# A change to a kernel

A Trainium2 kernel in raw Bass. Each change is traced through the code before it is run; then its result is given, and at the end why.

## The inputs

From the reference program:

~~~python
D_MODEL = 1024
BATCH = 1
SEQ = 512
DEPTH = 2
DEC_BATCH = 8
DEC_SEQ = 8
PAST_LEN = 4096
PAGE_SIZE = 128
N_MIXERS = 2
N_MLSTM = (DEPTH + 1) // 2
N_S5 = DEPTH // 2
M_HEADS = 8
QK_DIM = D_MODEL // 2
V_DIM = D_MODEL
DK = QK_DIM // M_HEADS
DV = V_DIM // M_HEADS
MLSTM_CHUNK = 64
IN_COLS = 2 * QK_DIM + 2 * V_DIM + 2 * M_HEADS
S5_GROUP = 16
S5_GROUPS = D_MODEL // S5_GROUP
S5_STATE = 64
DT_MIN = 0.001
DT_MAX = 0.1
D_FF = 4 * D_MODEL
EPS = 1e-6
kernel_name = "mlstm_s5_hybrid_decode_step"
~~~

The reference program's inputs, by name, type and shape:

~~~text
x_prompt: float32 [1, 512, 1024]
x_sample: float32 [8, 8, 1024]
state_mlstm_C: float32 [1, 8, 8, 64, 128]
state_mlstm_n: float32 [1, 8, 8, 64]
state_mlstm_m: float32 [1, 8, 8]
state_s5_re: float32 [1, 8, 64, 64]
state_s5_im: float32 [1, 8, 64, 64]
norm_mix_g: float32 [2, 1024]
norm_ffn_g: float32 [2, 1024]
norm_final_g: float32 [1024]
mlstm_w_in: float32 [1, 1024, 3088]
mlstm_b_i: float32 [1, 8]
mlstm_b_f: float32 [1, 8]
mlstm_head_norm_g: float32 [1, 1024]
mlstm_w_out: float32 [1, 1024, 1024]
s5_lambda_re: float32 [1, 64, 64]
s5_lambda_im: float32 [1, 64, 64]
s5_log_dt: float32 [1, 64]
s5_b_re: float32 [1, 64, 64, 16]
s5_b_im: float32 [1, 64, 64, 16]
s5_c_re: float32 [1, 64, 16, 64]
s5_c_im: float32 [1, 64, 16, 64]
s5_d: float32 [1, 1024]
s5_w_glu: float32 [1, 1024, 2048]
ffn_w_up: float32 [2, 1024, 4096]
ffn_w_down: float32 [2, 4096, 1024]
~~~

## The kernel

This version passes the check below. Parts that the changes do not touch are left out, as marked.

~~~python
from contextlib import ExitStack
import numpy as np
import concourse.bass as bass
from concourse import mybir
ALU = mybir.AluOpType
ACT = mybir.ActivationFunctionType
F32 = mybir.dt.float32
F32R = mybir.dt.float32r
P = 128
D = 1024
KT = D // P
B = 8
T = 8
TS = B * T
L = 512
N = TS + L
HN = N // 2
COLS = N // T
NB = L // P
H = 8
DK = 64
DV = 128
E1 = DV + 1
GATE_ROW = 96 + 16
FF = 4
G = 64
GC = 16
SP = 64
GP = G // 2
EPS = 1e-6
PAD = (T - 1) * GC
TAPS = PAD + T * GC
TWO_PI_HI = 6.28125
TWO_PI_LO = 0.0019353071795864769
MAGIC = 12582912.0
I_QKVO = 1
I_OUT = 25
I_FFN = (33, 113)
I_GLU = 97
HID0 = (8, 48)
N_SLABS = 177
V_MIX0, V_MIX1, V_FFN0, V_FFN1, V_FIN, V_HEAD, V_SKIP = range(7)
def build(nc, x_prompt, x_sample, st_C, st_n, st_m, st_re, st_im, g_mix, g_ffn, g_fin, w_in, b_i, b_f,
          g_head, w_out, lam_re, lam_im, log_dt, b_re, b_im, c_re, c_im, s5_d, w_glu, w_up, w_down,
          y_prompt, y_sample, p_C, p_n, p_m, p_re, p_im, s_C, s_n, s_m, s_re, s_im):
    d_taps = nc.dram_tensor("d_taps", (D, TAPS), F32, kind="Internal").ap()
    d_ub = nc.dram_tensor("d_ub", (H, L), F32, kind="Internal").ap()
    d_u = nc.dram_tensor("d_u", (D, T, COLS), F32, kind="Internal").ap()
    d_y = nc.dram_tensor("d_y", (D, T, COLS), F32, kind="Internal").ap()
# ... lines 50 to 54 left out
    ctx = ExitStack()
    with ctx:
        def sb(name, shape, dt=F32, stack=None):
            return (stack or ctx).enter_context(nc.sbuf_tensor(name, shape, dt))
# ... lines 59 to 62 left out
        R = sb("R", [P, N])
# ... lines 64 to 83 left out
            late = sb("late", [P, 2, KT, N], stack=late_taps)
# ... lines 85 to 92 left out
        with ExitStack() as mixer:
# ... lines 94 to 100 left out
            OT = sb("OT", [P, 5, E1], stack=mixer)
# ... lines 102 to 105 left out
            CP = sb("CP", [DK, 2, DV], stack=mixer)
            TK = sb("TK", [P, 5, P], stack=mixer)
            EX = sb("EX", [P, 5, 96], stack=mixer)
            SEL = sb("SEL", [8, H, P], stack=mixer)
            Msk = sb("Msk", [TS, TS], stack=mixer)
            MB = sb("MB", [TS, B], stack=mixer)
            st5 = sb("st5", [P, 8, 5], stack=mixer)
            Is = sb("Is", [TS, E1], stack=mixer)
        with ExitStack() as s5_mem:
            EC = sb("EC", [P, GP, SP], stack=s5_mem)
            ES = sb("ES", [P, GP, SP], stack=s5_mem)
            bb = sb("bb", [P, 2, GP, GC], stack=s5_mem)
            PW = sb("PW", [P, 3, T + 1, GP], stack=s5_mem)
            CA = sb("CA", [P, 2, GP, T + 1, GC], stack=s5_mem)
            CT = CA[:].rearrange("p r g j c -> p (r g j c)")
# ... lines 121 to 133 left out
            with ExitStack() as s5_run:
                GS = sb("GS", [P, 2, 4, T * GC], stack=s5_run)
# ... lines 136 to 143 left out
                sbuf = sb("sbuf", [P, N], stack=glu_mem)
                tb2 = sb("tb2", [P, N], stack=glu_mem)
                ys = sb("ys", [TS, D], stack=glu_mem)
        E = qkvo[:, 16 - KT:16, :].rearrange("p a n -> p (a n)")[:, 0:2688].rearrange("p (s n) -> p s n", s=2)
# ... lines 148 to 152 left out
            Cst = sb("Cst", [P, 2, 4, E1], stack=att)
        with ExitStack() as s5_a:
            U2 = sb("U2", [P, G, COLS], stack=s5_a)
            with ExitStack() as un_mem:
                unat = sb("unat", [P, 6, N], stack=un_mem)
                GT0 = sb("GT0", [P, 8, P], stack=un_mem)
        GT = (GT0[:], unat[:, 2:4].rearrange("p a n -> p (a n)")[:, 0:8 * P].rearrange("p (g m) -> p g m", g=8))
        hN = unat[:, 4, 0:2 * B * GP].rearrange("p (r b g) -> p r b g", r=2, b=B)
        yv = (acc[:], sqb[:])
        taps_of = [late[:, k % 2, k - k % 2:k - k % 2 + 2].rearrange("p a n -> p (a n)")[:, 0:8 * P]
                   .rearrange("p (g m) -> p g m", g=8) for k in range(KT)]
        gains_by = (cT[:].rearrange("p r (q j) c -> p r q (j c)", q=4), GS[:])
        with ExitStack() as taps_mem:
            bblk = sb("bblk", [P, 2, GP, 2, GC], stack=taps_mem)
            ktap = sb("ktap", [P, KT, TAPS], stack=taps_mem)
        with ExitStack() as fin_mem:
            xf = sb("xf", [P, KT, N], stack=fin_mem)
            ybuf = sb("ybuf", [P, NB, D], stack=fin_mem)
        finished = [ys] + [ybuf[:, i] for i in range(NB)]
        ps = ctx.enter_context(nc.psum_tensor("ps", [P, 8, 512], F32))
        def halves(ap):
            return ap.rearrange("p (n c) -> p n c", n=2)
        def steps(ap):
            return ap.rearrange("p (t b) -> p b t", t=T)
        def blocks(ap):
            return ap.rearrange("p (b t) -> p b t", t=T)
        def slab_ps(s):
            return ps[:, 2 * s:2 * s + 2, 0:HN]
        def sems(names):
            return [ctx.enter_context(nc.semaphore(n)) for n in names.split()]
# ... lines 183 to 192 left out
        (scaled, squared, hhi_done, hid_ready) = sems(
            "scaled squared hhi_done hid_ready")
        (gate_pe, gate_act, am_ready, q4_clear, q4_ready, m_ready, dec_rhs, tk_pe, ex_ready) = sems(
            "gate_pe gate_act am_ready q4_clear q4_ready m_ready dec_rhs tk_pe ex_ready")
        (att_const, kv_done, kv_act, kv_dve, osig_act, osig_ready, us_done, us_arg, us_exp, es_ready) = sems(
            "att_const kv_done kv_act kv_dve osig_act osig_ready us_done us_arg us_exp es_ready")
        (ub_out, s_done, exp_done, p_done, p_masked) = sems(
            "ub_out s_done exp_done p_done p_masked")
        (qblk_ready, ncol_ready, pv_done, ot_act, ot_ready, ssq_done, ms_ready, rstd_ready, htok_ready,
         ht_done, hf_ready) = sems(
            "qblk_ready ncol_ready pv_done ot_act ot_ready ssq_done ms_ready rstd_ready htok_ready ht_done "
            "hf_ready")
        (kws_ready, upa_done, upb_done, cb_done, c_new, n_pe, n_rows) = sems(
            "kws_ready upa_done upb_done cb_done c_new n_pe n_rows")
        (bb_done, pool_pre, taps_done, kt_act, taps_set, taps_out, h0_act) = sems(
            "bb_done pool_pre taps_done kt_act taps_set taps_out h0_act")
        (u_ready, u_out, row_sel, r2_pe, r2_act, r2_ready, un_ready) = sems(
            "u_ready u_out row_sel r2_pe r2_act r2_ready un_ready")
        (s5_set, gs_ready, gt_done, gt_ready, v_done, h_ready, cols_ready, hst_ready, sy_done, yev_ready, gel_done) = sems(
            "s5_set gs_ready gt_done gt_ready v_done h_ready cols_ready hst_ready sy_done yev_ready gel_done")
        (ssend_pe, ssend_rows, sig_done, glu_done) = sems(
            "ssend_pe ssend_rows sig_done glu_done")
        (fin_pe, fin_act, fin_ready, xf_ready, yt_done, y_act, y_dve, y_out, out_done) = sems(
            "fin_pe fin_act fin_ready xf_ready yt_done y_act y_dve y_out out_done")
        ub_in, raw_in, ps_free, c_in, c_out, u2_in, y2_out = (
            [ctx.enter_context(nc.semaphore(f"{n}{s}")) for s in range(2)]
            for n in ("ub_in", "raw_in", "ps_free", "c_in", "c_out", "u2_in", "y2_out"))
        mt_in, yn_in = ([ctx.enter_context(nc.semaphore(f"{n}{k}")) for k in range(KT)] for n in ("mt_in", "yn_in"))
        class Steps:
            def __init__(self, eng, own):
                self.eng, self.own, self.n = eng, own, 0
            def link(self, ins):
                self.n += 1
                ins.then_inc(self.own, 1)
                self.eng.wait_ge(self.own, self.n)
        def load_slab(sp, base, j, src):
            s = base % 2
            if base >= 2:
                sp.wait_ge(w_ready, base - 1 + 2 * j)
            sp.dma_start(raw[:, s], src).then_inc(raw_in[s], 16)
        def split_hi(act, base, j):
            s = base % 2
            if base >= 2:
                act.wait_ge(slab_done, base - 1 + 2 * j)
            act.wait_ge(raw_in[s], 16 * (base // 2 + 1) + 16 * j)
            nc.scalar.activation(whi[:, s], raw[:, s], ACT.Copy).then_inc(whi_done, 1)
        def split_lo(dve, base, j):
            s = base % 2
            dve.wait_ge(whi_done, base + 1 + 2 * j)
            nc.vector.tensor_tensor(wlo[:, s], raw[:, s], whi[:, s].bitcast(F32),
                                    ALU.subtract).then_inc(w_ready, 1)
        def product(pe, base, j, rhs, ready=None, ks=range(KT)):
            s = base % 2
            hi, lo = rhs
            if 0 in ks:
                pe.wait_ge(w_ready, base + 1 + 2 * j)
                if base >= 2:
                    pe.wait_ge(ps_free[s], base // 2 + j)
            for k in ks:
                if ready:
                    pe.wait_ge(ready[0], ready[1] + k + 1)
                for n, (w, a) in enumerate(((whi, hi), (whi, lo), (wlo, hi))):
                    for c in range(2):
                        last = nc.tensor.matmul(ps[:, 2 * s + c, 0:HN], w[:, s, k, :],
                                                a[:, k, c * HN:(c + 1) * HN],
                                                start=(k == 0 and n == 0), stop=(k == KT - 1 and n == 2))
            if KT - 1 in ks:
                last.then_inc(slab_done, 1)
        def stats(pe, stage):
            pe.wait_ge(acc_done, ACC0[stage + 1])
            for c in range(2):
                last = nc.tensor.matmul(ps[:, 4 + c, 0:HN], ones[:], acc[:, c * HN:(c + 1) * HN],
                                        start=True, stop=True)
            last.then_inc(stat_done, 1)
        def rms(act, n):
            act.wait_ge(stat_done, n + 1)
            nc.scalar.activation(halves(R[:]), ps[:, 4:6, 0:HN], ACT.Sqrt, bias=eps[:, 0:1],
                                 scale=1.0 / D).then_inc(rms_done, 1)
        def inv_rms(dve, n):
            dve.wait_ge(rms_done, n + 1)
            nc.vector.reciprocal(R[:], R[:]).then_inc(R_ready, 1)
            dve.wait_ge(R_ready, n + 1)
        def gain(v, k):
            return vec[:, v, k:k + 1] if isinstance(k, int) else vec[:, v, bass.ds(k, 1)]
        def tile(a, k):
            return a[:, k] if isinstance(k, int) else a[:, bass.ds(k, 1), :].rearrange("p a n -> p (a n)")
        X_SLABS = {1: (I_OUT, 1), 2: (I_FFN[0] + 56, 1), 3: (I_GLU + 1, 2), 4: (I_FFN[1] + 56, 1)}
        def wait_x(eng, stage, q, j=0):
            if stage == 0:
                eng.wait_ge(x_ready, q + 1)
            else:
                base, step = X_SLABS[stage]
                base += step * q
                eng.wait_ge(ps_free[base % 2], base // 2 + 1 + step * j)
        def prep_hi(act, q, j, stage, n, v):
            wait_x(act, stage, q, j)
            k = q + 2 * j
            nc.scalar.activation(tile(xg_hi, k), tile(x, k), ACT.Identity,
                                 scale=gain(v, k)).then_inc(xhi_done, 1)
        def prep_lo(dve, k, n, v):
            dve.wait_ge(xhi_done, KT * n + 1 + k)
            nc.vector.scalar_tensor_tensor(tile(xg_lo, k), tile(x, k), gain(v, k), tile(xg_hi, k).bitcast(F32),
                                           ALU.mult, ALU.subtract).then_inc(xg_ready, 1)
        sq0 = (sqb[:], qkvo[:, 23])
        ACC0 = (0, 8, 16, 23, 31, 38)
        def square_sums(pool, stage):
# ... lines 299 to 302 left out
            for k in range(1, ACC0[stage + 1] - n0):
                pool.wait_ge(acc_done, n0 + k)
                if stage:
# ... lines 306 to 308 left out
                    sq = sqb[:]
                else:
                    pool.wait_ge(sq0_done, k)
                    sq = sq0[k % 2]
                nc.gpsimd.tensor_tensor(acc[:], acc[:], sq, ALU.add).then_inc(acc_done, 1)
        def last_squares(dve, stage):
            wait_x(dve, stage, KT - 1)
            nc.vector.tensor_tensor(R[:], x[:, KT - 1], x[:, KT - 1], ALU.mult).then_inc(sq7_done, 1)
        GB = (6, 6, 2, 2, 2, 2, 2, 2)
        A2 = ps[:, 0].rearrange("p (r q c) -> p r q c", r=2, q=4)
        R2P = ps[:, 1, 0:COLS]
        GELUS = {6: (0, 1), 7: (2, 3), 8: (4, 5), 9: (6,), 10: (7,)}
        GELU_LOS = {7: (0, 1), 8: (2, 3), 9: (4, 5), 10: (6, 7)}
        YB = (0, 2, 6, 0, 2)
        OFF = [0, 512, 1024, 896]
        block = ctx.enter_context(nc.Block())
        @block.sync
        def _(sp):
            sp.dma_start(xtok[0:TS, 0, :], x_sample.rearrange("b t d -> (b t) d")).then_inc(x_in, 16)
            for i in range(NB):
                sp.dma_start(xtok[:, 1 + i, :], x_prompt[0, i * P:(i + 1) * P, :]).then_inc(x_in, 16)
            load_slab(sp, 0, 0, slab_in[:, :, 24 * P + 16 - P:24 * P + 16])
            load_slab(sp, 1, 0, slab_in[:, :, 0:P])
# ... lines 332 to 349 left out
            sp.dma_start(d_ub, qkvo[0:8, 24, TS:N]).then_inc(ub_out, 16)
            def load_u_row(h):
                if h < 2:
                    sp.wait_ge(ub_out, 16)
                    sp.wait_ge(acc_done, ACC0[1])
                else:
                    sp.wait_ge(exp_done, h - 1)
                sp.dma_start(Ub[h % 2], d_ub[h:h + 1, :].to_broadcast([P, L])).then_inc(ub_in[h % 2], 16)
# ... lines 358 to 363 left out
            def load_state(h):
                s = h % 2
                if h < 2:
                    sp.wait_ge(slab_done, 25)
                else:
                    sp.wait_ge(c_out[s], 16 * 3 * (h // 2) - 16)
                for b2 in range(2):
                    sp.dma_start(Cst[b2 * DK:(b2 + 1) * DK, s, :, 0:DV],
                                 st_C[0, b2::2, h].rearrange("b d e -> d b e")).then_inc(c_in[s], 16)
            load_state(0)
            load_state(1)
            sp.wait_ge(m_ready, 1)
            with nc.allow_non_contiguous_dma(reason="72 numbers"):
                sp.dma_start(s_m[0].rearrange("b h -> h b"), gs[:, MPT:MPT + B]).then_inc(out_done, 16)
                sp.dma_start(p_m[0].rearrange("b h -> h b"), gs[:, MPT + B:MPT + B + 1]).then_inc(out_done, 16)
            for h in range(H):
                s = h % 2
                sp.wait_ge(c_new, h + 1)
                for b2 in range(2):
                    sp.dma_start(s_C[0, b2::2, h].rearrange("b d e -> d b e"),
                                 Cst[b2 * DK:(b2 + 1) * DK, s, :, 0:DV]).then_inc(c_out[s], 16)
                if h + 2 < H:
                    load_state(h + 2)
                    load_u_row(h + 2)
                sp.dma_start(p_C[0, 0, h], CP[:, s, :]).then_inc(c_out[s], 16)
            sp.wait_ge(n_rows, 1)
            for b4 in range(4):
                for b2 in range(2):
                    sp.dma_start(s_n[0, 2 * b4 + b2], TK[b4 * 8:b4 * 8 + 8, 0, b2 * DK:(b2 + 1) * DK]).then_inc(out_done, 16)
            sp.dma_start(p_n[0, 0], TK[0:H, 1, 0:DK]).then_inc(out_done, 16)
            for c in range(4, KT):
                load_slab(sp, 25 + c, 0, slab_out[:, :, c * P:(c + 1) * P])
            def ffn_loads(l):
# ... lines 397 to 426 left out
            ffn_loads(0)
            def load_u(half):
                sp.wait_ge(u_out, 16 * (KT if half else 5))
                g = slice(half * G // 2, (half + 1) * G // 2)
                for i in range(T):
                    sp.dma_start(U2[i * GC:(i + 1) * GC, g, :],
                                 d_u.rearrange("(g c) t b -> t c g b", c=GC)[T - 1 - i, :, g]).then_inc(u2_in[half], 16)
            for k in range(KT):
                if k < 6:
                    load_slab(sp, I_FFN[0] + 58 + k, 0, slab_down[0][:, FF - 1, :, (k + 2) * P:(k + 3) * P])
                else:
                    load_slab(sp, I_GLU + k - 6, 0, slab_glu[:, :, D * (7 - k):D * (7 - k) + P])
                if k == 5:
                    sp.wait_ge(taps_out, 16)
                    load_u(0)
                sp.wait_ge(u_ready, k + 1)
                sp.dma_start(d_u[k * P:(k + 1) * P].rearrange("p t b -> p (t b)"), unat[:, k % 6]).then_inc(u_out, 16)
                if k == 3:
                    sp.wait_ge(taps_set, 1)
                    sp.dma_start(d_taps.rearrange("(k p) c -> p k c", p=P), ktap[:]).then_inc(taps_out, 16)
            def load_taps(k):
                for i in range(T):
                    sp.dma_start(taps_of[k][i * GC:(i + 1) * GC],
                                 d_taps[k * P:(k + 1) * P, i * GC:i * GC + P].rearrange("(g c) m -> c g m", c=GC)).then_inc(mt_in[k], 16)
            sp.wait_ge(slab_done, I_GLU)
            load_taps(0)
            load_taps(1)
            load_u(1)
            load_taps(2)
            load_taps(3)
            groups = ((0, 1), (2, 3), (4,), (5,), (6,), (7,))
            def fetch_y(n):
                sp.wait_ge(y2_out[n % 2], 16 * T * (n // 2 + 1))
                for k in groups[n]:
                    sp.dma_start(late[:, 0, k], d_y[k * P:(k + 1) * P].rearrange("p t b -> p (t b)")).then_inc(yn_in[k], 16)
            for n, group in enumerate(groups):
                for k in group:
                    if k + 4 < KT:
                        load_taps(k + 4)
                if n == 4:
                    for i in range(2):
                        load_slab(sp, I_GLU + 2 + i, 0, slab_glu[:, :, P + D * (1 - i):2 * P + D * (1 - i)])
                first, last = group[0], group[-1]
                sp.wait_ge(yev_ready, last + 1)
                for i in range(T):
                    sp.dma_start(d_y[first * P:(last + 1) * P].rearrange("(g c) t b -> t c g b", c=GC)[i],
                                 U2[i * GC:(i + 1) * GC, 8 * first:8 * last + 8, :]).then_inc(y2_out[n % 2], 16)
                fetch_y(n)
            sp.wait_ge(ssend_rows, 1)
            for hf in range(2):
                for ri, a in enumerate((s_re, s_im)):
                    sp.dma_start(a[0].rearrange("b (a g) p -> (b a) (g p)", g=2)[hf * P:(hf + 1) * P],
                                 srow[:, 2 * ri + hf, :]).then_inc(out_done, 16)
            for ri, a in enumerate((p_re, p_im)):
                sp.dma_start(a[0, 0].rearrange("(a g) p -> a (g p)", g=2), prow[ri * GP:(ri + 1) * GP, :]).then_inc(out_done, 16)
            with sp.Fori(0, 6) as j:
# ... lines 483 to 495 left out
        def _(pool):
# ... lines 497 to 530 left out
            def mask(h):
                e = E[:, h % 2]
                pool.wait_ge(p_done, h + 1)
                for j in range(NB):
                    blk = e[:, OFF[j]:OFF[j] + P]
                    last = nc.gpsimd.affine_select(out=blk, in_=blk, compare_op=ALU.is_ge, fill=0.0, base=0,
                                                   pattern=[[1, P]], channel_multiplier=-1)
                last.then_inc(p_masked, 1)
            def n_column(h):
                pool.wait_ge(c_in[h % 2], 32 * (h // 2 + 1))
                nc.gpsimd.tensor_copy(Cst[:, h % 2, :, DV], nT[:].rearrange("p (b h) -> p b h", b=4)[:, :, h]).then_inc(ncol_ready, 1)
# ... lines 542 to 544 left out
            def sample_queries(h):
                if h:
                    pool.wait_ge(pv_done, h)
                hp = h % 2 * DK
                for b2 in range(2):
                    last = nc.gpsimd.tensor_copy(
                        Qblk[b2 * DK:(b2 + 1) * DK, :].rearrange("p (b c) -> p b c", b=4)[:, :, b2 * T:(b2 + 1) * T],
                        qkvo[hp:hp + DK, h // 2, 0:TS].rearrange("p (b a t) -> p b a t", a=2, t=T)[:, :, b2, :])
                    if not b2:
                        own.link(last)
                last.then_inc(qblk_ready, 1)
                pool.wait_ge(qblk_ready, h + 1)
            def keys(h):
                s = h % 2
                if h >= 2:
                    pool.wait_ge(upb_done, h - 1)
                kc = slice(h % 2 * DK, (h % 2 + 1) * DK)
                own.link(nc.gpsimd.tensor_tensor(Kws[0:TS, s, 0, :], Ktok[0:TS, 0, h // 2, kc],
                                                 EX[0:TS, 0, h:h + 1].to_broadcast([TS, DK]), ALU.mult))
                own.link(nc.gpsimd.tensor_tensor(Kws[:, s, 1:5, :], Ktok[:, 1:5, h // 2, kc],
                                                 EX[:, 1:5, h:h + 1].to_broadcast([P, NB, DK]), ALU.mult))
                nc.gpsimd.tensor_tensor(Kblk[:, s], Kws[0:TS, s, 0, :].unsqueeze(1).to_broadcast([TS, B, DK]),
                                        MB[:].unsqueeze(2).to_broadcast([TS, B, DK]), ALU.mult).then_inc(kws_ready, 1)
# ... lines 568 to 585 left out
            def cmul(out_re, out_im, a, b, tmp):
                t = nc.gpsimd.tensor_tensor
                t(tmp[0], a[0], b[0], ALU.mult)
                own.link(t(tmp[1], a[1], b[1], ALU.mult))
                own.link(t(out_re, tmp[0], tmp[1], ALU.subtract))
                t(tmp[0], a[0], b[1], ALU.mult)
                own.link(t(tmp[1], a[1], b[0], ALU.mult))
                own.link(t(out_im, tmp[0], tmp[1], ALU.add))
            pool.wait_ge(out_done, 16 * 11)
            for s in range(2):
                pool.wait_ge(c_out[s], 16 * 3 * 4)
            pool.wait_ge(hid_ready, 8)
            one = lambda n, w: s5s[:, n, :].unsqueeze(2).to_broadcast([P, GP, w])
            nc.gpsimd.tensor_copy(EC[:, :, 0], s5s[:, COS8, :])
# ... lines 600 to 661 left out
            pool.wait_ge(bb_done, 1)
            pool.wait_ge(hid_ready, HID0[0] + 32)
            gains(1)
            gains(2)
# ... lines 666 to 668 left out
            own.link(nc.gpsimd.memset(rowsel, 0.0))
            nc.gpsimd.memset(rowsel[:, 7 * GC:8 * GC], 1.0).then_inc(row_sel, 1)
            square_sums(pool, 2)
            pool.wait_ge(r2_pe, 1)
            own.link(nc.gpsimd.memset(Hst[:, :, :, :, B:B + 1], 0.0))
            nc.gpsimd.memset(rho[:, :, :, 0:1], 0.0).then_inc(s5_set, 1)
# ... lines 675 to 692 left out
        def _(act):
# ... lines 694 to 763 left out
            def exps(h):
                e = E[:, h % 2]
                act.wait_ge(ub_in[h % 2], 16 * (h // 2 + 1))
                if h >= 2:
                    act.wait_ge(pv_done, h - 1)
                for j in range(NB):
                    w = L - j * P
                    last = nc.scalar.activation(e[:, OFF[j]:OFF[j] + w], Ub[h % 2][:, j * P:L], ACT.Exp, bias=TK[:, 1 + j, h:h + 1])
                last.then_inc(exp_done, 1)
            def head_hi(h):
                act.wait_ge(hf_ready, h + 1)
                nc.scalar.activation(hid_hi[:, h], qkvo[:, 16 + h], ACT.Copy).then_inc(hhi_done, 1)
# ... lines 776 to 800 left out
            with act.Fori(0, 4) as j:
                for q in range(2):
                    split_hi(act, 27 + q, j)
                    prep_hi(act, q, j, 1, 1, V_FFN0)
            def up_act(base, j, e, n, first=False):
                s = base % 2
                act.wait_ge(slab_done, base + 1 + 2 * j)
                nc.scalar.activation(halves(rbuf[:]), slab_ps(s), ACT.Relu).then_inc(ps_free[s], 1)
                split_hi(act, base + 2, j)
                if first:
                    rms(act, 1 + n)
                act.wait_ge(scaled, 32 * n + 1 + e)
                nc.scalar.activation(qbuf[:], tbuf[:], ACT.Square).then_inc(squared, 1)
                act.wait_ge(squared, 32 * n + 1 + e)
                return nc.scalar.activation
            def gains_out(k):
                s = k % 2
                act.wait_ge(gt_done, k + 1)
                if k >= 2:
                    act.wait_ge(v_done, k - 1)
                elif k == 1:
                    act.wait_ge(u_out, 16 * 4)
                nc.scalar.activation(GT[s].rearrange("p (r q) c -> p r (q c)", r=2), ps[:, GB[k]:GB[k] + 2, :],
                                     ACT.Copy).then_inc(gt_ready, 1)
            def ffn_act(l):
                up, down = I_FFN[l], I_FFN[l] + 8
                def tile_up(base, j, e, k, first=False):
                    up_act(base, j, e, l, first)
                    nc.scalar.activation(tile(hid_hi, k), qbuf[:], ACT.Copy).then_inc(hhi_done, 1)
# ... lines 830 to 863 left out
            def gelu(k):
                act.wait_ge(yn_in[k], 16)
                act.wait_ge(hid_ready, HID0[1] - KT + max(k - 1, 0))
                nc.scalar.activation(blocks(yv[k % 2]), steps(late[:, 0, k]), ACT.Gelu_apprx_tanh).then_inc(gel_done, 1)
                act.wait_ge(gel_done, k + 1)
                nc.scalar.activation(hid_hi[:, k], yv[k % 2], ACT.Copy).then_inc(hhi_done, 1)
            act.wait_ge(r2_pe, 1)
            nc.scalar.activation(R2[:], ps[:, 6, 0:COLS], ACT.Sqrt, bias=eps[:, 0:1], scale=1.0 / D).then_inc(r2_act, 1)
            def columns(k):
                g, s = slice(4 * k, 4 * k + 4), k % 2
                if k >= 2:
                    act.wait_ge(hst_ready, k - 1)
                    nc.scalar.activation(hP[:, :, 4 * k - 8:4 * k - 4], Hst[:, s, :, :, COLS], ACT.Copy)
                nc.scalar.activation(rho[:, s, :, 1:SP], s5s[:, MAG8, g].unsqueeze(2).to_broadcast([P, 4, SP - 1]), ACT.Copy)
                if k >= 2:
                    act.wait_ge(sy_done, k - 1)
                nc.scalar.activation(Hst[:, s, :, :, 0:B], h0[:, :, :, g].rearrange("p r b g -> p r g b"),
                                     ACT.Copy).then_inc(cols_ready, 1)
# ... lines 882 to 886 left out
            for i in range(KT + 3):
                if 0 < i < KT - 1:
                    gains_out(i + 1)
                if 0 <= i - 1 < KT:
                    k = i - 1
                    act.wait_ge(sy_done, k + 1)
                    if k + 2 < KT:
                        columns(k + 2)
                    nc.scalar.activation(U2[:, 8 * k:8 * k + 8, :].rearrange("p (q a) b -> p a q b", a=2),
                                         ps[:, 6:8, 0:4 * COLS].rearrange("p a (q b) -> p a q b", q=4),
                                         ACT.Copy).then_inc(yev_ready, 1)
                if i == KT:
                    act.wait_ge(hst_ready, KT)
                    for k in range(KT - 2, KT):
                        last = nc.scalar.activation(hP[:, :, 4 * k:4 * k + 4], Hst[:, k % 2, :, :, COLS], ACT.Copy)
                    last.then_inc(cols_ready, 1)
                for k in GELUS.get(i, ()):
                    gelu(k)
            act.wait_ge(ssend_pe, 1)
            nc.scalar.activation(srow[:].rearrange("p a b -> p (a b)"), ps[:, 4, :], ACT.Copy)
            nc.scalar.activation(prow[:], ps[0:2 * GP, 5, 0:P], ACT.Copy).then_inc(ssend_rows, 1)
# ... lines 908 to 929 left out
        def _(dve):
            own = Steps(dve, dve_step)
            V = nc.vector
# ... lines 933 to 962 left out
            def scale_in(base, j, t):
                s = base % 2
                dve.wait_ge(slab_done, base + 1 + 2 * j)
                V.tensor_tensor(halves(tile(qkvo, t)), slab_ps(s), halves(R[:]), ALU.mult).then_inc(ps_free[s], 1)
# ... lines 967 to 973 left out
            def pair_in(j):
                for q in range(2):
                    scale_in(3 + q, j, 2 + q + 2 * j)
                    split_lo(dve, 5 + q, j)
# ... lines 978 to 1010 left out
            def c_columns(ri):
                dve.wait_ge(craw_pe, ri + 1)
                for g2 in range(2):
                    hf = slice(g2 * SP, (g2 + 1) * SP)
                    last = V.tensor_copy(cT[hf, ri], ps[hf, 6:8, :].rearrange("p b (q g c) -> p (b q) g c", g=2, c=GC)[:, :, g2, :])
                last.then_inc(craw_ready, 1)
# ... lines 1017 to 1072 left out
            def weights(h):
                e = E[:, h % 2]
                dve.wait_ge(exp_done, h + 1)
                dve.wait_ge(s_done, h + 1)
                flat = ps[:].rearrange("p b c -> p (b c)")
                V.scalar_tensor_tensor(e[:, 0:1280], flat[:, 512:1792], DK ** -0.5, e[:, 0:1280], ALU.mult, ALU.mult)
                V.scalar_tensor_tensor(e[0:TS, 1280:1344], flat[0:TS, 1792:1856], DK ** -0.5, Es[:, h * TS:(h + 1) * TS],
                                       ALU.mult, ALU.mult).then_inc(p_done, 1)
            def decayed(h, b4, new):
                c = Cst[:, h % 2, b4, :]
                return V.scalar_tensor_tensor(c, c, dcy[:, h, b4:b4 + 1], new, ALU.mult, ALU.add)
            def states_a(h):
                dve.wait_ge(upa_done, h + 1)
                for b4 in range(3):
                    last = decayed(h, b4, ps[:, 7, b4 * E1:(b4 + 1) * E1])
                own.link(last)
                dve.wait_ge(cb_done, h + 1)
                V.tensor_copy(nN[:, :, h], Cst[:, h % 2, :, DV]).then_inc(c_new, 1)
            def states_b(h):
                dve.wait_ge(upb_done, h + 1)
                if h >= 2:
                    dve.wait_ge(c_out[h % 2], 16 * 3 * (h // 2))
                V.tensor_copy(CP[:, h % 2, :], ps[0:DK, 4, E1:E1 + DV])
                V.tensor_copy(nP[:, h:h + 1], ps[0:DK, 4, E1 + DV:2 * E1])
                decayed(h, 3, ps[:, 4, 0:E1]).then_inc(cb_done, 1)
            def gated(h):
                dve.wait_ge(osig_ready, h + 1)
                dve.wait_ge(ht_done, h + 1)
                o = qkvo[:, 16 + h]
                V.scalar_tensor_tensor(o[:, TS:N], ps[:, 6, :], gain(V_HEAD, h), o[:, TS:N], ALU.mult, ALU.mult)
                V.scalar_tensor_tensor(o[:, 0:TS], ps[:, 7, 448:512], gain(V_HEAD, h), o[:, 0:TS], ALU.mult,
                                       ALU.mult).then_inc(hf_ready, 1)
            def gated_lo(h):
                dve.wait_ge(hhi_done, h + 1)
                V.tensor_tensor(hid_lo[:, h], qkvo[:, 16 + h], hid_hi[:, h].bitcast(F32), ALU.subtract).then_inc(hid_ready, 1)
            dve.wait_ge(us_done, 1)
            V.tensor_tensor(Es.rearrange("s (h t) -> s h t", h=H), ps[0:TS, 7, :].rearrange("s (h t) -> s h t", h=H),
                            TK[0:TS, 0, 0:H].unsqueeze(2).to_broadcast([TS, H, TS]), ALU.add).then_inc(us_arg, 1)
            dve.wait_ge(us_arg, 1)
            V.tensor_scalar(Es, Es, 0.0, None, ALU.min).then_inc(us_arg, 1)
            dve.wait_ge(es_ready, 1)
            weights(0)
            def head_norm(h):
                own.link(V.scalar_tensor_tensor(st5[:, 0, :], OT[:, :, DV], -1.0, OT[:, :, DV], ALU.mult, ALU.max))
                own.link(V.tensor_tensor(st5[:, 0, :], st5[:, 0, :], EX[:, :, 32 + h], ALU.max))
                own.link(V.reciprocal(st5[:, 1, :], st5[:, 0, :]))
                own.link(V.tensor_tensor(st5[:, 3, :], st5[:, 1, :], st5[:, 1, :], ALU.mult))
                dve.wait_ge(ssq_done, h + 1)
                own.link(V.tensor_tensor(st5[:, 3, :], st5[:, 3, :], st5[:, 2, :], ALU.mult))
                V.tensor_scalar(st5[:, 4, :], st5[:, 3, :], 1.0 / DV, EPS, ALU.mult, ALU.add).then_inc(ms_ready, 1)
            def normed(h):
                dve.wait_ge(rstd_ready, h + 1)
                own.link(V.tensor_tensor(st5[:, 7, :], st5[:, 5, :], st5[:, 1, :], ALU.mult))
                V.tensor_tensor(Htok[:], OT[:, :, 0:DV], st5[:, 7, :].unsqueeze(2).to_broadcast([P, 5, DV]),
                                ALU.mult).then_inc(htok_ready, 1)
# ... lines 1128 to 1144 left out
            def add_down(base, j, m):
                s = base % 2
                dve.wait_ge(slab_done, base + 1 + 2 * j)
                V.tensor_tensor(halves(tile(x, m)), halves(tile(x, m)), slab_ps(s), ALU.add).then_inc(ps_free[s], 1)
# ... lines 1149 to 1153 left out
            def ffn_dve(l):
                up, down = I_FFN[l], I_FFN[l] + 8
                def tile_up(base, j, e, k, first=False):
                    s = base % 2
                    if first:
                        split_lo(dve, base + 2, j)
                        inv_rms(dve, 1 + l)
                    dve.wait_ge(ps_free[s], base // 2 + 1 + j)
                    V.tensor_tensor(tbuf[:], rbuf[:], R[:], ALU.mult).then_inc(scaled, 1)
                    if not first:
                        split_lo(dve, base + 2, j)
                    dve.wait_ge(hhi_done, HID0[l] + 1 + e)
                    V.tensor_tensor(tile(hid_lo, k), qbuf[:], tile(hid_hi, k).bitcast(F32),
                                    ALU.subtract).then_inc(hid_ready, 1)
                for e in range(2):
                    tile_up(up + e, 0, e, e, e == 0)
# ... lines 1170 to 1180 left out
                if l == 0:
                    for k in range(KT):
# ... lines 1183 to 1188 left out
                        if k >= 6:
                            dve.wait_ge(u_out, 16 * (k - 5))
                        V.tensor_scalar(steps(unat[:, k % 6]), blocks(x[:, k]), gain(V_MIX1, k), None, ALU.mult).then_inc(u_ready, 1)
                        if k < 6:
                            split_lo(dve, down + 50 + k, 0)
# ... lines 1194 to 1200 left out
            ffn_dve(0)
            dve.wait_ge(r2_act, 1)
            V.reciprocal(R2P, R2[:]).then_inc(r2_ready, 1)
            dve.wait_ge(r2_ready, 1)
            def normalised(k):
                dve.wait_ge(u2_in[k // 4], 16 * T)
                u = U2[:, 8 * k:8 * k + 8, :]
                V.tensor_tensor(u, u, R2P.unsqueeze(1).to_broadcast([P, 8, COLS]), ALU.mult).then_inc(un_ready, 1)
            normalised(0)
            normalised(1)
            def states(k):
# ... lines 1212 to 1220 left out
                if k == 0:
                    dve.wait_ge(u_out, 16 * KT)
                V.tensor_copy(hN[:, :, :, g].rearrange("p r b g -> p r g b"), v[:, :, :, 0:B]).then_inc(h_ready, 1)
                dve.wait_ge(h_ready, k + 1)
# ... lines 1225 to 1228 left out
                own.link(V.tensor_tensor_scan(flat(A2[:, 0]), flat(rho[:, s]), flat(A2[:, 0]), 0.0, ALU.mult, ALU.add))
                own.link(V.tensor_tensor(rot[:], A2, c, ALU.mult))
                own.link(V.tensor_tensor(A2, A2, sn, ALU.mult))
                if k >= 2:
                    dve.wait_ge(sy_done, k - 1)
                V.tensor_tensor(Hst[:, s, 0, :, B + 1:], rot[:, 1], A2[:, 0], ALU.subtract)
                V.tensor_tensor(Hst[:, s, 1, :, B + 1:], rot[:, 0], A2[:, 1], ALU.add).then_inc(hst_ready, 1)
            def gelu_lo(k):
                dve.wait_ge(hhi_done, HID0[1] - KT + 1 + k)
                dve.wait_ge(sy_done, k - k % 2 + 2)
                V.tensor_tensor(hid_lo[:, k], yv[k % 2], hid_hi[:, k].bitcast(F32), ALU.subtract).then_inc(hid_ready, 1)
            dve.wait_ge(s5_set, 1)
            for i in range(KT + 3):
                if i < KT:
                    states(i)
                if i + 2 < KT:
                    normalised(i + 2)
                if i in (4, 5):
                    split_lo(dve, I_GLU + i - 4, 0)
# ... lines 1248 to 1269 left out
            for i in range(5):
                n = TS if i == 0 else P
                dve.wait_ge(yt_done, i + 1)
                V.tensor_scalar(finished[i][:, 512:1024], ps[0:n, YB[i] + 1, :], fin[0:n, i:i + 1], None, ALU.mult).then_inc(y_dve, 1)
        @block.tensor
        def _(pe):
# ... lines 1276 to 1305 left out
            def pair_in(j):
                for q in range(2):
                    product(pe, 3 + q, j, xg)
            def c_turn(ri):
                for k in range(KT):
                    last = nc.tensor.transpose(ps[:, 6 + k // 4, k % 4 * P:(k % 4 + 1) * P],
                                               craw[:, ri, k].rearrange("p a b -> p (a b)"), ident[:])
                last.then_inc(craw_pe, 1)
# ... lines 1314 to 1352 left out
            def scores(h):
                if h:
                    pe.wait_ge(p_done, h)
                hp = h % 2 * DK
                q, k = qkvo[hp:hp + DK, h // 2], qkvo[hp:hp + DK, 4 + h // 2]
                for j, (b, c) in enumerate(((1, 0), (2, 0), (3, 0), (2, 384))):
                    w = L - j * P
                    nc.tensor.matmul(ps[:, b, c:c + w], k[:, TS + j * P:TS + (j + 1) * P], q[:, TS + j * P:N],
                                     start=True, stop=True)
                nc.tensor.matmul(ps[0:TS, 3, 256:320], k[:, 0:TS], q[:, 0:TS], start=True, stop=True).then_inc(s_done, 1)
            def heads_out(h):
                pe.wait_ge(htok_ready, h + 1)
                pe.wait_ge(c_new, h + 1)
                if h:
                    pe.wait_ge(hf_ready, h)
                for i in range(NB):
                    nc.tensor.transpose(ps[:, 6, i * P:(i + 1) * P], Htok[:, 1 + i, :], ident[:])
                nc.tensor.transpose(ps[:, 7, 448:512], Htok[0:TS, 0, :], ident[0:TS, 0:TS]).then_inc(ht_done, 1)
# ... lines 1371 to 1388 left out
            def key_values(h, b4, out):
                return nc.tensor.matmul(out, Kblk[:, h % 2, 2 * b4:2 * b4 + 2, :].rearrange("s b d -> s (b d)"),
                                        Vtok[0:TS, 0, h, :], start=True, stop=True)
            def updates_a(h):
                pe.wait_ge(kws_ready, h + 1)
                if h:
                    pe.wait_ge(hf_ready, h)
                for b4 in range(3):
                    last = key_values(h, b4, ps[:, 7, b4 * E1:(b4 + 1) * E1])
                last.then_inc(upa_done, 1)
            def updates_b(h):
                pe.wait_ge(ot_act, h + 1)
                pe.wait_ge(kws_ready, h + 1)
                key_values(h, 3, ps[:, 4, 0:E1])
                for j in range(NB):
                    last = nc.tensor.matmul(ps[0:DK, 4, E1:2 * E1], Kws[:, h % 2, 1 + j, :], Vtok[:, 1 + j, h, :],
                                            start=(j == 0), stop=(j == NB - 1))
                last.then_inc(upb_done, 1)
# ... lines 1407 to 1412 left out
            for h in range(H + 1):
# ... lines 1414 to 1417 left out
                if h:
                    updates_a(h - 1)
                if h < H:
                    sums(h)
                else:
                    pe.wait_ge(p_done, H)
                    product(pe, I_OUT, 0, hid, (hid_ready, 0), range(KT - 1))
                if h:
                    heads_out(h - 1)
            product(pe, I_OUT + 1, 0, hid, None, range(KT - 1))
            pe.wait_ge(c_new, H)
            pe.wait_ge(hf_ready, H)
            nc.tensor.transpose(ps[0:32, 6, 256:384], nN[:].rearrange("p b h -> p (b h)"), ident[:])
            nc.tensor.transpose(ps[0:H, 7, 0:DK], nP[:], ident[0:DK, 0:DK]).then_inc(n_pe, 1)
            for i in range(2):
                product(pe, I_OUT + i, 0, hid, (hid_ready, 0), (KT - 1,))
            with pe.Fori(0, 3) as j:
                for q in range(2):
                    product(pe, 27 + q, j, hid)
            def taps():
                pe.wait_ge(bb_done, 1)
                pe.wait_ge(gt_ready, 1)
                for k in range(KT):
                    for q in range(4):
                        g = 4 * k + q
# ... lines 1443 to 1451 left out
            def gains_turn(k):
                pe.wait_ge(gs_ready, k + 1)
                if k == 1:
                    pe.wait_ge(kt_act, 2)
                elif k >= 2:
                    pe.wait_ge(gt_ready, k)
                for ri in range(2):
                    for q in range(4):
                        last = nc.tensor.transpose(ps[:, GB[k] + ri, q * P:(q + 1) * P], gains_by[k % 2][:, ri, q, :], ident[:])
                last.then_inc(gt_done, 1)
# ... lines 1462 to 1488 left out
            def block_sums(k):
                s = k % 2
                pe.wait_ge(gt_ready, k + 1)
                if k:
                    pe.wait_ge(h_ready, k)
                pe.wait_ge(un_ready, k + 1)
                for q in range(4):
                    for g2 in range(2):
                        hf = slice(g2 * SP, (g2 + 1) * SP)
                        for ri in range(2):
                            last = nc.tensor.matmul(ps[hf, 4 + ri, q * COLS:(q + 1) * COLS], GT[s][:, 4 * ri + q, hf],
                                                    U2[:, 8 * k + 2 * q + g2, :], start=True, stop=True)
                last.then_inc(v_done, 1)
            def answers(k):
                s = k % 2
                pe.wait_ge(hst_ready, k + 1)
                pe.wait_ge(cols_ready, k + 1)
                pe.wait_ge(mt_in[k], 16 * T)
                if k:
                    pe.wait_ge(yev_ready, k)
                for q in range(4):
                    o = [ps[:, 6 + g2, q * COLS:(q + 1) * COLS] for g2 in range(2)]
                    for g2 in range(2):
                        nc.tensor.matmul(o[g2], taps_of[k][:, 2 * q + g2, :], U2[:, 8 * k + 2 * q + g2, :], start=True, stop=False)
                    for ri in range(2):
                        for g2 in range(2):
                            st = slice(g2 * SP, (g2 + 1) * SP)
                            last = nc.tensor.matmul(o[g2], CA[st, ri, 4 * k + q, 1:T + 1, :].rearrange("p j c -> p (j c)"),
                                                    Hst[st, s, ri, q, 0:COLS], start=False, stop=(ri == 1))
                last.then_inc(sy_done, 1)
            pe.wait_ge(acc_done, ACC0[3])
            pe.wait_ge(row_sel, 1)
            pe.wait_ge(gt_ready, 2)
            for a in (acc, R):
                if a is R:
                    pe.wait_ge(sq7_done, 1)
                for i in range(T):
                    hf, c = slice(i // 4 * 64, i // 4 * 64 + 64), (7 - i % 4) * GC
                    last = nc.tensor.matmul(ps[hf, 6, 0:COLS], rowsel[:, c:c + 64], a[:, T - 1 - i::T],
                                            start=(i % 4 == 0 and a is acc), stop=(i % 4 == 3 and a is R))
            last.then_inc(r2_pe, 1)
            pe.wait_ge(ps_free[0], I_GLU // 2 + 1)
            pe.wait_ge(ps_free[1], I_GLU // 2)
            pe.wait_ge(h0_act, 1)
            pe.wait_ge(r2_act, 1)
            for i in range(KT + 1):
                if i < KT:
# ... lines 1536 to 1575 left out
_INS = ['x_prompt', 'x_sample', 'state_mlstm_C', 'state_mlstm_n', 'state_mlstm_m', 'state_s5_re', 'state_s5_im',
# ... lines 1577 to 1579 left out
_OUTS = [(1, L, D), (B, T, D), (1, 1, H, DK, DV), (1, 1, H, DK), (1, 1, H), (1, 1, G, SP), (1, 1, G, SP),
         (1, B, H, DK, DV), (1, B, H, DK), (1, B, H), (1, B, G, SP), (1, B, G, SP)]
def kernel(**inputs):
# ... lines 1583 to 1586 left out
    for name in _INS:
        a = np.ascontiguousarray(inputs[name])
        arrays[f"in_{name}"] = a
        args.append(nc.dram_tensor(f"in_{name}", a.shape, mybir.dt.from_np(a.dtype), kind="ExternalInput").ap())
    for i, shape in enumerate(_OUTS):
        args.append(nc.dram_tensor(f"out_{i}", shape, F32, kind="ExternalOutput").ap())
# ... lines 1593 to 1596 left out
~~~

## The check

Each version is built for the chip and then run in the instruction-level simulator with its race detector on. The run must end, and the outputs must be finite and agree with the reference within bounds. A version can fail by a data race, a semaphore race, a deadlock, NaN or inf, wrong values, a read of memory that it has not written, or a refusal by the build. The simulator fills memory that was never written with NaN and refuses most reads of bytes that still belong to an earlier tile. The race detector takes semaphore waits and drains, with what follows from them, as order. Queue order serves between TensorE's matmuls and transposes, except in the row-tile case below; on another engine it does not order a compute instruction's write after an earlier compute instruction's read, whatever the distance. It also counts as data races, when nothing orders them, two engines on one PSUM bank and 32-partition quadrant, reads included; two matmuls from different row tiles of one tiling mode into one bank and quadrant; and two Pool instructions in which different Q7 cores both read or both write the same 16 partitions, the cores being counted from each operand's start partition. A wait on an engine's compute instruction covers its earlier compute instructions. Most reads of SBUF or PSUM bytes last written under another tensor's name are refused, padding included.

## Change 1, to the kernel above

~~~diff
--- before.py
+++ after.py
@@ -159,8 +159,9 @@
         GT = (GT0[:], unat[:, 2:4].rearrange("p a n -> p (a n)")[:, 0:8 * P].rearrange("p (g m) -> p g m", g=8))
         hN = unat[:, 4, 0:2 * B * GP].rearrange("p (r b g) -> p r b g", r=2, b=B)
         yv = (acc[:], sqb[:])
-        taps_of = [late[:, k % 2, k - k % 2:k - k % 2 + 2].rearrange("p a n -> p (a n)")[:, 0:8 * P]
-                   .rearrange("p (g m) -> p g m", g=8) for k in range(KT)]
+        taps_pair = [late[:, j // 2, 4 * (j % 2):4 * (j % 2) + 4].rearrange("p a n -> p (a n)")[:, 0:16 * P]
+                     .rearrange("p (g m) -> p g m", g=16) for j in range(4)]
+        taps_of = [taps_pair[k // 2][:, k % 2 * 8:k % 2 * 8 + 8] for k in range(KT)]
         gains_by = (cT[:].rearrange("p r (q j) c -> p r q (j c)", q=4), GS[:])
         with ExitStack() as taps_mem:
             bblk = sb("bblk", [P, 2, GP, 2, GC], stack=taps_mem)
@@ -206,8 +207,8 @@
             "kws_ready upa_done upb_done cb_done c_new n_pe n_rows")
         (bb_done, pool_pre, taps_done, kt_act, taps_set, taps_out, h0_act) = sems(
             "bb_done pool_pre taps_done kt_act taps_set taps_out h0_act")
-        (u_ready, u_out, row_sel, r2_pe, r2_act, r2_ready, un_ready) = sems(
-            "u_ready u_out row_sel r2_pe r2_act r2_ready un_ready")
+        (u_ready, u_out, y7_out, row_sel, r2_pe, r2_act, r2_ready, un_ready) = sems(
+            "u_ready u_out y7_out row_sel r2_pe r2_act r2_ready un_ready")
         (s5_set, gs_ready, gt_done, gt_ready, v_done, h_ready, cols_ready, hst_ready, sy_done, yev_ready, gel_done) = sems(
             "s5_set gs_ready gt_done gt_ready v_done h_ready cols_ready hst_ready sy_done yev_ready gel_done")
         (ssend_pe, ssend_rows, sig_done, glu_done) = sems(
@@ -217,7 +218,8 @@
         ub_in, raw_in, ps_free, c_in, c_out, u2_in, y2_out = (
             [ctx.enter_context(nc.semaphore(f"{n}{s}")) for s in range(2)]
             for n in ("ub_in", "raw_in", "ps_free", "c_in", "c_out", "u2_in", "y2_out"))
-        mt_in, yn_in = ([ctx.enter_context(nc.semaphore(f"{n}{k}")) for k in range(KT)] for n in ("mt_in", "yn_in"))
+        mt_in = [ctx.enter_context(nc.semaphore(f"mt_in{j}")) for j in range(4)]
+        yn_in = [ctx.enter_context(nc.semaphore(f"yn_in{k}")) for k in range(KT)]
         class Steps:
             def __init__(self, eng, own):
                 self.eng, self.own, self.n = eng, own, 0
@@ -319,6 +321,7 @@
         R2P = ps[:, 1, 0:COLS]
         GELUS = {6: (0, 1), 7: (2, 3), 8: (4, 5), 9: (6,), 10: (7,)}
         GELU_LOS = {7: (0, 1), 8: (2, 3), 9: (4, 5), 10: (6, 7)}
+        Y_GROUPS = ((0, 1), (2, 3), (4, 5), (6,), (7,))
         YB = (0, 2, 6, 0, 2)
         OFF = [0, 512, 1024, 896]
         block = ctx.enter_context(nc.Block())
@@ -378,13 +381,14 @@
                 sp.dma_start(p_m[0].rearrange("b h -> h b"), gs[:, MPT + B:MPT + B + 1]).then_inc(out_done, 16)
             for h in range(H):
                 s = h % 2
+                if h + 2 < H:
+                    load_u_row(h + 2)
                 sp.wait_ge(c_new, h + 1)
                 for b2 in range(2):
                     sp.dma_start(s_C[0, b2::2, h].rearrange("b d e -> d b e"),
                                  Cst[b2 * DK:(b2 + 1) * DK, s, :, 0:DV]).then_inc(c_out[s], 16)
                 if h + 2 < H:
                     load_state(h + 2)
-                    load_u_row(h + 2)
                 sp.dma_start(p_C[0, 0, h], CP[:, s, :]).then_inc(c_out[s], 16)
             sp.wait_ge(n_rows, 1)
             for b4 in range(4):
@@ -444,33 +448,36 @@
                 if k == 3:
                     sp.wait_ge(taps_set, 1)
                     sp.dma_start(d_taps.rearrange("(k p) c -> p k c", p=P), ktap[:]).then_inc(taps_out, 16)
-            def load_taps(k):
+            def load_taps(j):
                 for i in range(T):
-                    sp.dma_start(taps_of[k][i * GC:(i + 1) * GC],
-                                 d_taps[k * P:(k + 1) * P, i * GC:i * GC + P].rearrange("(g c) m -> c g m", c=GC)).then_inc(mt_in[k], 16)
+                    sp.dma_start(taps_pair[j][i * GC:(i + 1) * GC],
+                                 d_taps[2 * j * P:(2 * j + 2) * P, i * GC:i * GC + P].rearrange("(g c) m -> c g m", c=GC)).then_inc(mt_in[j], 16)
             sp.wait_ge(slab_done, I_GLU)
             load_taps(0)
+            load_u(1)
             load_taps(1)
-            load_u(1)
             load_taps(2)
-            load_taps(3)
-            groups = ((0, 1), (2, 3), (4,), (5,), (6,), (7,))
+            def store_y(n, steps):
+                first, last = Y_GROUPS[n][0], Y_GROUPS[n][-1]
+                sp.wait_ge(yev_ready, last + 1)
+                for i in steps:
+                    sp.dma_start(d_y[first * P:(last + 1) * P].rearrange("(g c) t b -> t c g b", c=GC)[i],
+                                 U2[i * GC:(i + 1) * GC, 8 * first:8 * last + 8, :]).then_inc(y2_out[n % 2], 16)
             def fetch_y(n):
-                sp.wait_ge(y2_out[n % 2], 16 * T * (n // 2 + 1))
-                for k in groups[n]:
+                if n == 4:
+                    sp.wait_ge(y2_out[0], 16 * T * 2 + 16 * 4)
+                    sp.wait_ge(y7_out, 16 * 4)
+                else:
+                    sp.wait_ge(y2_out[n % 2], 16 * T * (n // 2 + 1))
+                for k in Y_GROUPS[n]:
                     sp.dma_start(late[:, 0, k], d_y[k * P:(k + 1) * P].rearrange("p t b -> p (t b)")).then_inc(yn_in[k], 16)
-            for n, group in enumerate(groups):
-                for k in group:
-                    if k + 4 < KT:
-                        load_taps(k + 4)
-                if n == 4:
+            for n in range(len(Y_GROUPS)):
+                if n == 3:
                     for i in range(2):
                         load_slab(sp, I_GLU + 2 + i, 0, slab_glu[:, :, P + D * (1 - i):2 * P + D * (1 - i)])
-                first, last = group[0], group[-1]
-                sp.wait_ge(yev_ready, last + 1)
-                for i in range(T):
-                    sp.dma_start(d_y[first * P:(last + 1) * P].rearrange("(g c) t b -> t c g b", c=GC)[i],
-                                 U2[i * GC:(i + 1) * GC, 8 * first:8 * last + 8, :]).then_inc(y2_out[n % 2], 16)
+                store_y(n, range(4) if n == 4 else range(T))
+                if n == 0:
+                    load_taps(3)
                 fetch_y(n)
             sp.wait_ge(ssend_rows, 1)
             for hf in range(2):
@@ -895,6 +902,11 @@
                     nc.scalar.activation(U2[:, 8 * k:8 * k + 8, :].rearrange("p (q a) b -> p a q b", a=2),
                                          ps[:, 6:8, 0:4 * COLS].rearrange("p a (q b) -> p a q b", q=4),
                                          ACT.Copy).then_inc(yev_ready, 1)
+                    if k == KT - 1:
+                        act.wait_ge(yev_ready, KT)
+                        for i in range(4, T):
+                            act.dma_start(d_y[k * P:(k + 1) * P].rearrange("(g c) t b -> t c g b", c=GC)[i],
+                                          U2[i * GC:(i + 1) * GC, 8 * k:8 * k + 8, :]).then_inc(y7_out, 16)
                 if i == KT:
                     act.wait_ge(hst_ready, KT)
                     for k in range(KT - 2, KT):
@@ -1235,7 +1247,7 @@
                 V.tensor_tensor(Hst[:, s, 1, :, B + 1:], rot[:, 0], A2[:, 1], ALU.add).then_inc(hst_ready, 1)
             def gelu_lo(k):
                 dve.wait_ge(hhi_done, HID0[1] - KT + 1 + k)
-                dve.wait_ge(sy_done, k - k % 2 + 2)
+                dve.wait_ge(sy_done, 6 if k < 4 else 8)
                 V.tensor_tensor(hid_lo[:, k], yv[k % 2], hid_hi[:, k].bitcast(F32), ALU.subtract).then_inc(hid_ready, 1)
             dve.wait_ge(s5_set, 1)
             for i in range(KT + 3):
@@ -1424,13 +1436,13 @@
                     product(pe, I_OUT, 0, hid, (hid_ready, 0), range(KT - 1))
                 if h:
                     heads_out(h - 1)
-            product(pe, I_OUT + 1, 0, hid, None, range(KT - 1))
+            product(pe, I_OUT + 1, 0, hid, None, range(4))
             pe.wait_ge(c_new, H)
             pe.wait_ge(hf_ready, H)
             nc.tensor.transpose(ps[0:32, 6, 256:384], nN[:].rearrange("p b h -> p (b h)"), ident[:])
             nc.tensor.transpose(ps[0:H, 7, 0:DK], nP[:], ident[0:DK, 0:DK]).then_inc(n_pe, 1)
-            for i in range(2):
-                product(pe, I_OUT + i, 0, hid, (hid_ready, 0), (KT - 1,))
+            product(pe, I_OUT, 0, hid, (hid_ready, 0), (KT - 1,))
+            product(pe, I_OUT + 1, 0, hid, None, range(4, KT))
             with pe.Fori(0, 3) as j:
                 for q in range(2):
                     product(pe, 27 + q, j, hid)
@@ -1503,7 +1515,7 @@
                 s = k % 2
                 pe.wait_ge(hst_ready, k + 1)
                 pe.wait_ge(cols_ready, k + 1)
-                pe.wait_ge(mt_in[k], 16 * T)
+                pe.wait_ge(mt_in[k // 2], 16 * T)
                 if k:
                     pe.wait_ge(yev_ready, k)
                 for q in range(4):
~~~

### Trace

1. The hunks in order.
- `taps_pair`/`taps_of`: four pair views of `late`, with `taps_of[k]` cut from them.
- `y7_out` is added; `mt_in` becomes four semaphores; `yn_in` stays eight.
- `Y_GROUPS` replaces `groups`, with five groups.
- SP: `load_u_row(h + 2)` moves ahead of `sp.wait_ge(c_new, h + 1)`.
- SP: `load_taps(j)` loads pairs; `load_u(1)`, `load_taps(1)` and `load_taps(3)` are reordered; there are `store_y` and a new `fetch_y`; the last group's store is split 4 + 4.
- ACT: four DMAs of U2 group 7 to `d_y`, incrementing `y7_out`.
- DVE: `gelu_lo` waits for `sy_done` 6 or 8.
- PE: `I_OUT + 1` is split at k = 4; `answers` waits on `mt_in[k // 2]`.

2. Tap geometry. A slice of four tiles holds 4*576 = 2304 elements, of which 16*128 = 2048 are used. Pair 0 is `late[:, 0, 0:4]`, pair 1 `late[:, 0, 4:8]`, pair 2 `late[:, 1, 0:4]`, pair 3 `late[:, 1, 4:8]`. For j = 0, i = 0 the source is rows 0:256, columns 0:128, seen as [16, 16, 128], and the destination is 16 partitions by [16, 128]. For k = 1, groups 8..15 are rows 128:256. For k = 7, pair 3 groups 8..15 are rows 896:1024. Each pair has 8 DMAs, so `mt_in[j]` ends at 128 = 16*T, the value `answers` awaits. Indices and counts agree.

3. Can `fetch_y` overwrite live taps? Group 0 writes `late[:, 0, 0]` and `[:, 0, 1]`, bytes of pair 0, after `yev_ready` 2, hence after `sy_done` 2: answers 0 and 1 are over. Group 1 writes tiles 2, 3 of the same pair. Group 2 writes tiles 4, 5 of pair 1, read by k = 2, 3, after `yev_ready` 6. Tiles 6 and 7 come later. Pairs 2 and 3 are never touched by `fetch_y`. Closed.

4. DVE `gelu_lo`. The old waits were 2, 2, 4, 4, 6, 6, 8, 8; the new ones are 6 four times, then 8 four times. They match pair 2 (k = 4, 5, finished at `sy_done` 6) and pair 3 (finished at 8), which suggests that `hid_lo[:, k]` lies over `late[:, 1, k]`; the allocations are left out. For a cycle: `gelu_lo(0)` runs at DVE trip 7, when `states(5)` has already been issued, so answers 5 does not need it. No cycle appears.

5. SP `load_u_row`. At h = 0 it loads row 2 into `Ub[0]` after `exp_done` 1, so `exps(0)` has read it. At h = 5 it loads row 7 after `exp_done` 6, so `exps(5)` has finished. `exps(h)` needs row h, issued two trips earlier, and `pv_done` h - 1, so it does not wait for the state store of head h. Neither a race nor a cycle shows.

6. PE output slabs. `product(pe, I_OUT, ..., range(KT - 1))` waits for `hid_ready` 1..7, which covers k = 0..3 of `I_OUT + 1`. Then `I_OUT` k = 7 waits for 8, covering the remaining k = 4..7 issued without a ready wait. Slab 25 uses banks 2 and 3, slab 26 banks 0 and 1, and the transposes go to banks 6 and 7. `start` is set only at k = 0, and `slab_done` rises for 25 before 26. Each accumulation group keeps its own banks, so the interleaving is sound.

7. Y store counts. `y2_out[0]` gets 128 from n = 0, 128 from n = 2 and 64 from n = 4: 320 = 16*8*2 + 64. `y2_out[1]` gets 128 and 256. `y7_out` gets 64. Each earlier total is awaited before the next increments are issued. The Trainium skill's DMA page says a full count means the data landed, and the two waits of n = 4 ask for the full counts. The ACT DMAs follow `act.wait_ge(yev_ready, KT)`, so the U2 evacuation has finished. The slab loads at n = 3 need `w_ready` 98 + 0 and 99 - 0 at most, coming from the DVE splits at trips 4 and 5, with no dependence on group 7.

8. Neighbours of the added ACT block. The enclosing loop is `for i in range(KT + 3):`, and the addition is `for i in range(4, T):` in the same function scope. Does the inner variable change what follows? The addition runs when k == 7, which is outer i = 8. After it, i = 7. The rest of that trip then tests:
- `if i == KT:` compares 7 with 8 and is false. The last two hP copies and the ninth `cols_ready` increment are not emitted.
- `GELUS.get(i, ())` returns the entry for 7, (2, 3), instead of (4, 5).
The outer iterator then gives 9 and 10, so gelu 6 and 7 are emitted. The emitted sequence is 0, 1, 2, 3, 2, 3, 6, 7.

9. The repeated `gelu(2)`, by semaphore. Its `yn_in[2]` wait of 16 is already met. Its `hid_ready` wait is 48 - 8 + 1 = 41, which covers only `gelu_lo(0)`. The first `gelu(3)` had waited for 42, `gelu_lo(1)`. The repeat then writes `yv[0]`, which is `acc`. On DVE, `gelu_lo(2)` reads `yv[0]` after `hhi_done` 43, issued at trip 8, and increments `hid_ready` to 43. No ACT wait before the repeated write reaches 43. The new `yev_ready` wait and `sy_done` 8 depend on `states(7)`, which DVE issues before `gelu_lo(2)`, so they do not cover it either. Result: an ACT write against a DVE read of `acc`, unordered.

10. The repeat also breaks its own ordering. The write to `yv[0]` raises `gel_done` to 5, yet `act.wait_ge(gel_done, k + 1)` asks for 3, met long before. The following `ACT.Copy` reads `yv[0]` with no wait on the Gelu that wrote it. The second `gelu(3)` does the same with `yv[1]`: its wait of 4 is stale. Both are same-engine read-after-write pairs without a completing wait, on every schedule.

11. Later consequences. `hhi_done` still reaches 48, since eight gelus are emitted, so DVE does not stall there; `hid_hi[:, 4]` and `[:, 5]` are never refreshed. The missing `cols_ready` increment probably starves the PE send of the final states, whose wait is in lines left out; ACT would then hang at `ssend_pe`. If `hid_hi` lies over `late[:, 0]`, the repeat also reads `late[:, 0, 2]` after `hid_hi` was written there, which would be refused; that rests on unseen allocations.

12. Weighing. The tap, count, row-load and PE edits close. The reused `i` does not: it is certain, and the unordered accesses to `acc` and `sqb` come from printed lines, before ACT reaches its wait on `ssend_pe`. A hang from the missing `cols_ready`, and a refused read of `late`, are the rivals, both partly behind omitted lines. The forecast is a data race at the repeated `gelu(2)`.

Verdict before the run: it fails with a data race (chance of passing: 2 in 100).

### Result

The version read memory that it had not written, or went out of bounds.

~~~text
RuntimeError: Attempt to read data for sbuf tensor late (id: 27) accessed memory that's potentially conflicting with
  - hid_hi (line 58, 
~~~

## Trying a fix

Steps 8 and 11 found this fault. Line 58 is only the message's locator for `hid_hi`, and its text is cut there. The refused read of `late` is likely repeated `gelu(2)` taking `late[:, 0, 2]`, overwritten by the first `hid_hi[:, 2]`. The DMA loop needs its own variable.

~~~diff
--- before.py
+++ after.py
@@ -905,7 +905,7 @@
                     if k == KT - 1:
                         act.wait_ge(yev_ready, KT)
-                        for i in range(4, T):
-                            act.dma_start(d_y[k * P:(k + 1) * P].rearrange("(g c) t b -> t c g b", c=GC)[i],
-                                          U2[i * GC:(i + 1) * GC, 8 * k:8 * k + 8, :]).then_inc(y7_out, 16)
+                        for y_step in range(4, T):
+                            act.dma_start(d_y[k * P:(k + 1) * P].rearrange("(g c) t b -> t c g b", c=GC)[y_step],
+                                          U2[y_step * GC:(y_step + 1) * GC, 8 * k:8 * k + 8, :]).then_inc(y7_out, 16)
                 if i == KT:
                     act.wait_ge(hst_ready, KT)
~~~

Trip 8 keeps i = 8, so the ninth `cols_ready` increment and `gelu(4)`, `gelu(5)` return, and each Gelu reads its tile of `late` once. The four DMAs keep their slices and `y7_out` still reaches 64. The patch adds no count and no storage. The risk left is a second fault, in the moved tap pairs or the reordered loads, which this stop hid; the printed waits cover those, so a pass is likely. Chance of passing: 91 in 100.

The patched version passed the check.

The pass confirms that separating the DMA index from the outer `i` removes the refused read; the patched version was not run on a chip. It cures the fault and gives up nothing of the change: the four ACT stores and their `y7_out` counts stay. That the refused instruction was the repeated `gelu(2)` is an inference over left-out allocations, as the try's "likely" says. No run tested the other hunks one by one.

## Why change 1 failed

Python has one variable `i` in a function, so an inner `for` rebinds it for the rest of the outer trip. The rule that most reads of SBUF or PSUM bytes last written under another tensor's name are refused comes from the statement of the check. Before the change no loop over `i` stood in this printed branch, and each gelu was emitted once.

A chip would be harmed too, by the code: gelu 4 and 5 are never computed, so `hid_hi[:, 4]` and `[:, 5]` lack their values, and a `cols_ready` increment is lost (not run).

The trace in hindsight. Step 8 found the cause and its sequence is right. Step 12 forecast the wrong kind of failure. It placed the unordered `acc` access above the refused read that step 11 had named. Both belong to one instruction, the repeated `nc.scalar.activation(blocks(yv[k % 2]), steps(late[:, 0, k]), ACT.Gelu_apprx_tanh)`. The race was assumed to be reported first, with nothing to show that.

The printed code hinted at the overlap. Step 4 read `dve.wait_ge(sy_done, 6 if k < 4 else 8)` as a sign that `hid_lo` lies over `late[:, 1]`. The companion `hid_hi` over `late[:, 0]` was a natural inference. With it the repeated read would be refused in ACT's own program order, after the write by the first `gelu(2)`. The races of steps 9 and 10 rest on missing order and need no overlap in time either, so timing alone did not rank the two.

Those races and the hang of step 11 were not seen in a run. The patched version emits each gelu once and restores the `cols_ready` increment, so it has none of the three. The recounts of steps 2, 3, 5, 6 and 7 hold.

To carry over. When a change adds a Python loop inside an unrolled emission loop, check whether it rebinds the outer variable and list what the rest of that trip then emits. Where a repeated read follows a write to a tensor that may overlap, weigh the refused read at least as high as a race at the same instruction.
